# A change to a kernel

A Trainium2 kernel in raw Bass. Each change is traced through the code before it is run; then its result is given, and at the end why.

## The inputs

From the reference program:

~~~python
D_MODEL = 1024
BATCH = 1
SEQ = 256
DEPTH = 2
MIX_WIDTH = D_MODEL
GDN_HEADS = 4
GDN_HEAD_DIM = 128
GDN_WIDTH = GDN_HEADS * GDN_HEAD_DIM
GDN_CONV = 4
GDN_CHUNK = 64
NSA_HEADS = 8
NSA_KV_HEADS = 2
NSA_HEAD_DIM = 64
NSA_WIDTH = NSA_HEADS * NSA_HEAD_DIM
NSA_KV_WIDTH = NSA_KV_HEADS * NSA_HEAD_DIM
CMP_LEN = 32
CMP_STRIDE = 16
CMP_HIDDEN = 2 * NSA_HEAD_DIM
SEL_BLOCK = 64
N_SELECT = 16
WINDOW = 512
Q_BLOCK = 128
ROPE_THETA = 500000.0
ROT_DIM = NSA_HEAD_DIM // 4
D_FF = 2816
N_ADA = 9
NORM_EPS = 1e-6
IN_SIZES = (3 * GDN_WIDTH, GDN_WIDTH, GDN_HEADS, GDN_HEADS,
            NSA_WIDTH, NSA_KV_WIDTH, NSA_KV_WIDTH, NSA_KV_WIDTH,
            NSA_KV_WIDTH, NSA_KV_WIDTH, NSA_KV_WIDTH, 3 * NSA_HEADS)
IN_WIDTH = sum(IN_SIZES)
N_MIXERS = 2
N_META = 16
BLOCK = 128
EPS = 1e-6
NEG_INF = -1e30
FOX_HEADS = 16
FOX_HEAD_DIM = D_MODEL // FOX_HEADS
FOX_IN = 3 * D_MODEL + FOX_HEADS
FOX_FORGET_BIAS = 2.0
HG_HEADS = 8
HG_KEY_DIM = 128
N_GROUPS = 4
TOP_K = 2
def setup_inputs(seed=0):
    out = dict(first_inputs(seed))
    for name, value in second_inputs(seed + 1).items():
        if name != "x":
            out[name + "_2"] = value
    return out
def setup_inputs(seed=0):
    import zlib
    import numpy as np
    out = dict(_drawn_inputs(seed))
    spreads = {}
    factors = {'norm_g': 2.789,
     'gdn_norm_g': 5.031,
     'cmp_pe_k': 4.696,
     'nsa_norm_g': 4.081,
     'fox_norm_2': 3.613,
     'fox_b_f_2': 2.75,
     'fox_q_norm_2': 4.021,
     'fox_k_norm_2': 7.068,
     'hg_norm_2': 3.996,
     'hg_b_f_2': 64.0,
     'hg_lb_logits_2': 2.976,
     'hg_o_norm_2': 14.468,
     'moe_b_grp_2': 23.765,
     'moe_b_rt_2': 16.221,
     'moe_norm_2': 6.003}
    for name, (base, spread) in spreads.items():
        noise = np.random.default_rng([zlib.crc32(name.encode()), seed]).standard_normal(out[name].shape)
        drawn = base * np.exp(spread * noise) if base else spread * noise
        out[name] = jnp.asarray(drawn.astype(out[name].dtype))
    for name, factor in factors.items():
        out[name] = (out[name] * factor).astype(out[name].dtype)
    return out
~~~

## The kernel

This version passes the check below. Parts that the changes do not touch are left out, as marked.

~~~python
from contextlib import ExitStack
import numpy as np
import concourse.bass as bass
from concourse import mybir
P = 128
D = 1024
KC = D // P
T1 = 256
META = 16
T2 = T1 + META
DEPTH = 2
NADA = 9 * D // P
# ... lines 13 to 15 left out
NE = 32
W = 64
SLOTS = 2 * T2
# ... lines 19 to 24 left out
RING = 8
COLS = 256
# ... lines 27 to 38 left out
def layout(items):
    at, out = 0, {}
    for name, width in items:
        out[name] = (at, width)
        at += width
# ... lines 44 to 50 stand in the diff
                    ("moe_g", 2 * KC), ("a_log", DEPTH * GH), ("dt", DEPTH * GH), ("moe_b", DEPTH * 36),
                    ("fox_bf_row", FOXH), ("w2k", DEPTH * 64), ("w2v", DEPTH * 64), ("pek", DEPTH * 16),
                    ("pev", DEPTH * 16), ("wf", KC * FOXH), ("wr", DEPTH * KC * 36)])
def stage_list():
    out = [("ada", 0, 0, ADA_PART)]
    for l in range(DEPTH):
        out += [("ffn", l, 0), ("mix", l), ("ffn", l, 1)]
# ... lines 58 to 85 stand in the diff
            out += [("foxin", s, "pe") for s in range(12)] + [("foxout", s, "pe") for s in range(4)]
        elif st[0] == "hg":
            out += [("hgin", s, "pe") for s in range(16)] + [("hgout", s, "pe") for s in range(4)]
        elif st[0] == "moe":
            steps = [(e, h) for e in range(NE) for h in range(2)]
            out += [("egate", st[1], *steps[0], "pe"), ("eup", st[1], *steps[0], "pe")]
            for s in range(len(steps)):
                if s + 1 < len(steps):
                    out += [("egate", st[1], *steps[s + 1], "pe"), ("eup", st[1], *steps[s + 1], "pe")]
# ... lines 95 to 105 stand in the diff
            out.append(("up_done", count["up_done"] + 2))
            continue
        if s[0] in ("up", "eup"):
            name, n = "up_done", 2
# ... lines 110 to 116 stand in the diff
        out.append((name, count[name]))
# ... lines 118 to 121 left out
def stage_jobs(st):
    out = []
    if st[0] == "mix":
        out += [("qkv", c, c // 2, c % 2 * P, "act") for c in range(12)]
        out += [("z", c, 6 + c // 2, c % 2 * P, "act") for c in range(4)]
        out += [("nq", c, 8 + c // 2, c % 2 * P, "act") for c in range(4)]
        out += [("nk", 0, 10, 0, "act"), ("vc", 0, 10, P, "act")]
        for i, slab in ((1, 11), (2, 12)):
            out += [("nk", i, slab, 0, "act")] + [("vtok", (i - 1, t), slab, P, "dve") for t in range(2)]
        out += [("gba", t, 13, 0, "dve") for t in range(2)]
        out += [("cmp", c, 14 + c, 0, "act") for c in range(2)]
        out += [("out", c, 16 + c // 2, c % 2 * P, "dve") for c in range(KC)]
    elif st[0] == "fox":
        out += [("fq", c, c // 2, c % 2 * P, "dve") for c in range(2 * KC)]
        out += [("fv", (i, t), 8 + i, 0, "act") for i in range(4) for t in range(3)]
        out += [("out", c, 12 + c // 2, c % 2 * P, "dve") for c in range(KC)]
    elif st[0] == "hg":
        out += [("hq", c, c // 2, c % 2 * P, "act") for c in range(2 * KC)]
        out += [("hv", (i, t), 8 + i, 0, "act") for i in range(4) for t in range(3)]
        out += [("hgate", c, 12 + c // 2, c % 2 * P, "act") for c in range(KC)]
        out += [("out", c, 16 + c // 2, c % 2 * P, "dve") for c in range(KC)]
    return out
def job_table(stages):
    jobs, read, n = [], [], {"act": 0, "dve": 0}
    for st in stages:
# ... lines 147 to 151 left out
def x_written(stages):
    out, steps, jobs, dve_jobs, h = [("x_in", 32)], 0, 0, 0, 0
    for st in stages:
        h += KC if st[0] != "ada" else 0
        if st[0] in ("ffn", "moe"):
            steps += FFN_STEPS if st[0] == "ffn" else 2 * NE
            out.append(("y_added", KC * steps))
        elif st[0] in ("mix", "fox", "hg"):
# ... lines 160 to 223 left out
def const_pack():
# ... lines 225 to 235 left out
    lev = [((q // (2 * s) == k // (2 * s)) & (q % (2 * s) >= s) & (k % (2 * s) < s)).astype(float)
           for s in (2 ** i for i in range(LEVELS))]
    out["lev"] = np.concatenate(lev, axis=1)
    out["levT"] = np.concatenate([m.T for m in lev], axis=1)
    out["cneg"] = np.concatenate([np.where(16 * np.arange(NCMP)[None] + 31 <= t0 + q, 0.0, NEG) for t0, _ in KT1], axis=1)
    d = r % 64
# ... lines 242 to 247 stand in the diff
    plan = slab_plan(stages)
    slabs = np.zeros((len(plan), P, SLAB), np.float32)
    for i, s in enumerate(plan):
# ... lines 251 to 258 left out
class Marks:
    def __init__(self, noted=None):
        self.noted = noted
        self.seen = {}
    def put(self, engine, key):
        seen = self.seen.setdefault(engine, {})
        assert key not in seen, key
        seen[key] = len(seen) + 1
    def value(self, engine, key):
        return self.noted[engine][key] if self.noted else 1
def build(nc, ap, stages, marks):
    plan = slab_plan(stages)
    free = releases(plan)
    with ExitStack() as ctx:
        sb = lambda name, shape, dt=F32: ctx.enter_context(nc.sbuf_tensor(name, shape, dt))
# ... lines 274 to 289 left out
        cond = sb("cond", [P, KC])
        rstd = sb("rstd", [P, T2])
        acc = sb("acc", [P, 4, COLS])
        arena, arena_parts = twice("arena", [P, 21640])
        ps = ctx.enter_context(nc.psum_tensor("ps", [P, 8, 512], F32))
        col = lambda name, i=0, n=1: vec[:, VEC[name][0] + i:VEC[name][0] + i + n]
        cst = lambda name, i=0, n=P: const[:, CONST[name][0] + i:CONST[name][0] + i + n]
        ident, ones, upper = cst("ident"), cst("ones"), cst("upper")
        eps = cst("eps", 0, 1)
        def view(at, *shape, whole=arena):
# ... lines 300 to 302 left out
                return v
# ... lines 304 to 311 stand in the diff
            *(f"{n}{l}" for l in range(2) for n in ("gb_in", "gb_ps", "gb_ready", "gated", "xe_ready",
                                                    "sparse_pe", "sparse_act", "sparse_dve")))}
        slot_loaded = [sem(f"slot{i}_loaded") for i in range(RING)]
        def slab_here(eng, i):
            eng.wait_ge(slot_loaded[i % RING], 16 * (i // RING + 1))
        def slab_view(i, k=KC):
            return ring[:, i % RING, :].rearrange("p (k n) -> p k n", k=k)
# ... lines 319 to 322 left out
        block = ctx.enter_context(nc.Block())
        @block.sync
        def _(sp):
            sp.dma_start(vec[:], ap["vec"]).then_inc(s["consts"], 16)
            sp.dma_start(const[:], ap["const"]).then_inc(s["consts"], 16)
            sp.dma_start(x[:, :, META:T2], ap["xT"].rearrange("p (k n) -> p k n", k=KC)).then_inc(s["x_in"], 16)
            sp.dma_start(x[:, :, 0:META], ap["metaT"].rearrange("p (k n) -> p k n", k=KC)).then_inc(s["x_in"], 16)
            sp.dma_start(arena[:, 0:T1].bitcast(I32), ap["pos"]).then_inc(s["pos_in"], 16)
            def load(i):
                if i >= RING:
                    name, value = free[i - RING]
                    sp.wait_ge(s[name], value)
                w = slab_width(plan[i])
                sp.dma_start(ring[:, i % RING, 0:w], ap["slabs"][i, :, 0:w]).then_inc(slot_loaded[i % RING], 16)
            at, t = 0, 0
            for st in stages:
                if st[0] != "moe":
                    n = len(slab_plan([st]))
                    for i in range(at, at + n):
                        load(i)
                    at += n
                    t += FFN_STEPS if st[0] == "ffn" else 0
                    continue
                total, body = 3 * 2 * NE, 24
                trips = (total - 10) // body
                for i in range(at, at + 10):
                    load(i)
                with sp.Fori(0, trips) as it:
                    for k in range(body):
                        slot = (at + 10 + k) % RING
                        step, r = divmod(k, 3)
                        if r < 2:
                            sp.wait_ge(s["up_done"], it * 16 + 2 * (t + step + 2))
                        else:
                            sp.wait_ge(s["y_done"], it * (8 * KC) + KC * (t + step + 1))
                        src = ap["slabs"][bass.ds(it * body + (at + 10 + k), 1)].rearrange("o p c -> (o p) c")
                        sp.dma_start(ring[:, slot, :], src).then_inc(slot_loaded[slot], 16)
                for i in range(at + 10 + body * trips, at + total):
                    load(i)
                at += total
                t += 2 * NE
            name, value = x_written(stages)[-1]
            sp.wait_ge(s[name], value)
            sp.dma_start(ap["outT"].rearrange("p (k n) -> p k n", k=KC), x[:, :, META:T2]).then_inc(s["out_done"], 16)
            sp.wait_ge(s["out_done"], 16)
        def stepper(engine, l=None):
            eng = {"pe": nc.tensor, "act": nc.scalar, "dve": nc.vector}[engine]
# ... lines 370 to 373 left out
            def await_(other, *key):
                eng.wait_ge(s[name(other)], marks.value(name(other), key))
# ... lines 376 to 381 left out
        UU, PPP, LO = 0, 1024, 2048
        KCMP, HC, VCMP, CB = SMALL + 264, 11108, 11168, 11296
        VB, KBE, KD, DECT, LL, QE, TT, OT, NW, STATE, VN = (11300, 12324, 13348, 14372, 15396, 16420, 17444, 18468,
# ... lines 385 to 391 left out
        for st_ in stages:
            job_at.append(job_at[-1] + len(stage_jobs(st_)))
# ... lines 394 to 400 stand in the diff
        before = lambda q, e: sum(j[4] == e for j in jobs[:job_at[q]])
# ... lines 402 to 432 left out
        slab_at = [0]
# ... lines 434 to 444 left out
        def norm_of(st):
# ... lines 446 to 450 left out
            at = KC * st[1] if at is None else at
# ... lines 452 to 506 stand in the diff
            def w(name, value, per_trip):
# ... lines 508 to 512 left out
            def run_jobs(q, st, lo, hi, slab, job, rhs=h):
                n = T1 if st[0] == "mix" else T2
                seen = None
                for i, (kind, idx, sl, c0, _) in list(enumerate(stage_jobs(st)))[lo:hi]:
# ... lines 517 to 526 stand in the diff
                        pe.wait_ge(s[job_read[j - 4][0]], job_read[j - 4][1])
                    wt = slab_view(nth_slab(st, slab, sl))
                    if kind == "cmp":
                        wt, kc2 = slab_view(nth_slab(st, slab, sl), 16), view(KC2, 2, 2, T1)
# ... lines 531 to 537 left out
                    elif kind in ("vtok", "gba", "fv", "hv"):
# ... lines 539 to 541 left out
                        if kind == "gba":
                            wt = ring[:, nth_slab(st, slab, sl) % RING, 0:KC * 32].rearrange("p (k n) -> p k n", k=KC)
# ... lines 544 to 550 left out
                    mm.then_inc(s["proj_done"], 1)
            def gdn(q, l):
# ... lines 553 to 584 left out
                tri, uu, pp, lo = view(TT, 8, P), view(UU, 8, P), view(PPP, 8, P), view(LO, 8, P)
                for lev in range(LEVELS):
                    for t in range(2):
                        await_("dve", q, "lo", lev, t)
# ... lines 589 to 593 left out
                        for i in range(GH):
# ... lines 595 to 600 stand in the diff
                            await_("dve", q, "vb", t)
# ... lines 602 to 610 left out
                        if lev < LEVELS - 1:
                            for i in range(GH):
                                p = GH * t + i
# ... lines 614 to 619 stand in the diff
                        mm = nc.tensor.matmul(ps[:, 6 + t, i * P:(i + 1) * P], qo[:, 4 + i, t * P:(t + 1) * P],
# ... lines 621 to 728 left out
                tiles = KT1 if st[0] == "mix" else KT2
# ... lines 730 to 878 left out
            def sparse_pe(q, l, slab, t0):
                mark2, await2 = stepper("pe", l)
                steps = 2 * NE
                def up_s(k):
# ... lines 883 to 896 left out
                    mm.then_inc(s["up_done"], 2)
                def down_s(k):
# ... lines 899 to 910 left out
                    mm.then_inc(s["y_done"], KC)
# ... lines 912 to 940 left out
                for d in range(KC):
                    if d >= 4:
                        pe.wait_ge(s["y_added"], KC * (t0 + steps) - 2 * KC + 2 * (d - 3))
# ... lines 944 to 959 left out
            def dense_pe(q, l, slab, t0):
# ... lines 961 to 967 left out
                def step(k):
# ... lines 969 to 995 left out
            def norm(n_norm, n):
                for k in range(KC):
                    if k % 4 == 0:
# ... lines 999 to 1017 stand in the diff
                return nc.tensor.matmul(out, w_lo, v_hi, start=False, stop=stop)
            def up_split(t, i, n, first=False):
                for f in range(2):
# ... lines 1021 to 1023 left out
                    for j, b in ((0, 0), (1, 2)):
                        if f == 0:
                            pe.wait_ge(s["w_lo"], split_at[i + j] + 1)
                        hi, lo = hi_slab(i + j), low_view(i + j)
# ... lines 1028 to 1031 left out
                    mm.then_inc(s["up_done"], 1)
            def down_split(t, i, n, first=False):
                hi, lo = hi_slab(i, 2), low_view(i, 2)
                pe.wait_ge(s["hid_done"], 2 * t + 2)
                pe.wait_ge(s["w_lo"], split_at[i] + 1)
                for d in range(KC):
# ... lines 1038 to 1043 left out
                    mm.then_inc(s["y_done"], 1)
            def up(t, i, n, first=False):
                for f in range(2):
# ... lines 1047 to 1049 left out
                    for j, b in ((0, 0), (1, 2)):
                        if f == 0:
                            slab_in(i + j)
                        wt = slab_view(i + j)
# ... lines 1054 to 1056 left out
                    mm.then_inc(s["up_done"], 1)
            def down(t, par, i, n, first=False):
                wt = slab_view(i, 2)
                w("hid_done", 2 * t + 2, 16)
                slab_in(i)
                for d in range(KC):
                    if not (first and d < 2):
                        w("y_added", KC * t + d - 1, 8 * KC)
                    for f in range(2):
                        mm = nc.tensor.matmul(bank(4 + d % 2, n), wt[:, f, d * P:(d + 1) * P], hid[:, par, f, 0:n],
# ... lines 1067 to 1080 stand in the diff
                n_norm += 1
                n_mul += KC
                n_ready += KC if shift else 0
                if st[0] == "final":
                    continue
                pe.wait_ge(s["h_ready" if shift else "h_mul"], n_ready if shift else n_mul)
                if st[0] == "ffn":
                    pe.wait_ge(s["h_lo"], KC * (n_ffn + 1))
                    n_ffn += 1
                    up_split(t, slab, n, first=(t == 0))
                    slab += 2
                    for a in range(FFN_STEPS):
# ... lines 1093 to 1114 stand in the diff
                    await_("dve", q, "y_gdn")
# ... lines 1116 to 1151 left out
        def _(act):
# ... lines 1153 to 1156 left out
            def link(ins):
                chain[0] += 1
                ins.then_inc(s["act_chain"], 1)
                act.wait_ge(s["act_chain"], chain[0])
            def split_hi(i):
                m = split_at[i]
                slab_here(act, i)
                if m >= HI_RING:
                    name, value = free[split_slabs[m - HI_RING]]
# ... lines 1166 to 1173 stand in the diff
                    await_("dve", q, "conv", g)
# ... lines 1175 to 1211 left out
                for lev in range(LEVELS):
                    for t in range(2):
                        await_("pe", q, "p", lev, t)
                        if lev:
# ... lines 1216 to 1221 stand in the diff
                mark(nc.scalar.activation(nw, four(1), ACT.Copy, scale=-1.0), q, "nw")
                await_("pe", q, "vn", 0)
                mark(nc.scalar.copy(vn[:, 0:4], four(2)), q, "vn", 0)
# ... lines 1225 to 1264 left out
                def copy(n):
                    br, i, j = units[n]
                    _, _, vv, tiles, keys = attn_operands(st, br, i, j)
                    qn = tiles[i][1]
                    await_("pe", q, "turn", n)
                    if n >= 2:
                        await_("pe", q, "pv", n - 2)
                    for e in range(2):
                        c = 0
                        if vv[e][0][1] < P:
                            kn = vv[e][0][1]
                            ins = nc.scalar.copy(pt[0:kn, n % 2, e, 0:qn], ps[0:kn, 4 + e, 0:qn])
                            c = 1
                        if c < len(vv[e]):
                            m = len(vv[e])
                            ins = nc.scalar.copy(pt[:, n % 2, e, c * P:m * P], ps[:, 4 + e, c * P:m * P])
                    mark(ins, q, "pt", n)
# ... lines 1282 to 1293 left out
                tiles = KT1 if st[0] == "mix" else KT2
# ... lines 1295 to 1324 left out
            def value_in(q, job, i):
                idx = stage_jobs(("fox",))[i][1]
                act.wait_ge(s["proj_done"], job + i + 1)
                size = KT2[idx[1]][1]
                nc.scalar.copy(view(FV, 3, D)[0:size, idx[1], idx[0] * COLS:(idx[0] + 1) * COLS],
                               ps[0:size, (job + i) % 4, 0:COLS]).then_inc(s["proj_act"], 1)
# ... lines 1331 to 1463 left out
            def dense_act(q, l, t0):
                steps = 2 * NE
                def gates(e):
                    w(f"gb_ps{l}", e + 1, 4)
                    nc.scalar.copy(view(GBC, 2, T2)[:, e % 2], bank(6, T2)).then_inc(s[f"gb_ready{l}"], 1)
# ... lines 1469 to 1496 left out
            def norm(q, n_norm, n_h, n, shift, splits=()):
                name, value = written[q]
                act.wait_ge(s[name], value)
                for i in range(2):
                    nc.scalar.activation(sq[:, 4 * i:4 * i + 4, 0:n], x[:, 4 * i:4 * i + 4, T2 - n:T2], ACT.Square)\
                        .then_inc(s["sq_ready"], 1)
                for i in splits:
                    split_hi(i)
                act.wait_ge(s["ss_ready"], n_norm + 1)
                link(nc.scalar.activation(rstd[:, 0:n], bank(7, n), ACT.Ln, scale=1.0 / D, bias=eps))
                nc.scalar.activation(rstd[:, 0:n], rstd[:, 0:n], ACT.Exp, scale=-0.5).then_inc(s["rstd_ready"], 1)
                if shift:
                    for k in range(KC):
                        act.wait_ge(s["h_mul"], n_h + k + 1)
# ... lines 1511 to 1513 left out
                        nc.scalar.activation(h[:, k, 0:n], h[:, k, 0:n], ACT.Identity, bias=shift(k))\
                            .then_inc(s["h_ready"], 1)
# ... lines 1516 to 1518 left out
            act.wait_ge(s["consts"], 32)
            nc.scalar.activation(cond[:], col("c", 0, KC), ACT.Silu).then_inc(s["cond_ready"], 1)
            act.wait_ge(s["table_ready"], 2)
            nc.scalar.activation(sin[:], sin[:], ACT.Sin).then_inc(s["rope_ready"], 1)
            nc.scalar.activation(cos[:], cos[:], ACT.Sin).then_inc(s["rope_ready"], 1)
            t = n_norm = n_h = 0
# ... lines 1525 to 1530 stand in the diff
                norm(q, n_norm, n_h, n, shift, seq[0:2])
                n_norm += 1
                n_h += KC
                if st[0] == "ffn":
                    for i in seq[2:5]:
                        split_hi(i)
                    for u in range(2 * t, 2 * (t + FFN_STEPS)):
# ... lines 1538 to 1540 left out
                                split_hi(i)
# ... lines 1542 to 1552 stand in the diff
                        src = bank((job + i) % 4, T1)
                        if kind == "z":
                            ins = nc.scalar.activation(zs[:, idx], src, ACT.Silu)
# ... lines 1556 to 1563 left out
                    for c in range(2):
                        act.wait_ge(s["proj_done"], job + 31 + c)
# ... lines 1566 to 1589 left out
        def _(dve):
# ... lines 1591 to 1594 left out
            def link(ins):
                chain[0] += 1
                ins.then_inc(s["dve_chain"], 1)
                dve.wait_ge(s["dve_chain"], chain[0])
            def tick(ins):
                chain[0] += 1
                ins.then_inc(s["dve_chain"], 1)
                return chain[0]
            mark, await_ = stepper("dve")
            def conv(q, l):
# ... lines 1605 to 1607 left out
                for g in range(3):
                    for tap in range(4):
                        for c in range(4 * g, 4 * g + 4):
# ... lines 1611 to 1618 left out
                                                                     op0=ALU.mult, op1=ALU.add)
# ... lines 1620 to 1627 stand in the diff
                    src, xd = bank((job + first + c) % 4, n), x[:, c, T2 - n:T2]
                    if st[0] == "mix":
# ... lines 1630 to 1634 left out
            def gdn(q, l, job):
# ... lines 1636 to 1715 left out
                tri, uu, lo = view(TT, 8, P), view(UU, 8, P), view(LO, 8, P)
# ... lines 1717 to 1719 left out
                for lev in range(LEVELS):
# ... lines 1721 to 1726 left out
                        mark(nc.vector.tensor_tensor(lo[:, s4], dd[:, s4], m4, ALU.mult), q, "lo", lev, t)
# ... lines 1728 to 1738 left out
                    for t in range(2):
# ... lines 1740 to 1748 left out
                        mark(nc.vector.tensor_tensor(uu[:, s4], uu[:, s4], four(2 + t), ALU.subtract), q, "u", lev, t)
# ... lines 1750 to 1755 stand in the diff
# ... lines 1756 to 2046 left out
                def take(e):
                    at = dve.value_load(expert_at(e, trip[0]), min_val=0, max_val=SLOTS)
                    w("y_done", KC * (t0 + 2 * e + 2), 8 * KC)
                    if e:
                        w("y_added", KC * (t0 + 2 * e), 8 * KC)
                    ins = nc.vector.tensor_copy(view(YS, KC, SLOTS + W)[:, :, bass.ds(at, W)],
                                                ps[:, 4 + e % 2, :].rearrange("p (k n) -> p k n", k=KC))
                    if e < NE - 1:
                        ins.then_inc(s["y_added"], 2 * KC)
                    else:
                        mark2(ins, "ys")
# ... lines 2058 to 2092 left out
                    mark(nc.vector.tensor_scalar(r[:, 52:56], cst("iota", 0, 4)[0:size], r[:, 104:105], None,
                                                 ALU.is_equal), q, "goh", t)
# ... lines 2095 to 2137 left out
            def dense_dve(q, l, t0):
# ... lines 2139 to 2156 left out
                def step(k):
# ... lines 2158 to 2184 left out
            def norm(n_norm, n_h, n, scale, shift, out, last):
# ... lines 2186 to 2188 left out
                dve.wait_ge(s["rstd_ready"], n_norm + 1)
                for k in range(KC):
# ... lines 2191 to 2198 stand in the diff
                                        col("ada_b", l * NADA + 2 * lo, 2 * (hi - lo)), ALU.add)\
                    .then_inc(s["ada_col"], 1)
            def split_lo(i):
                dve.wait_ge(s["w_hi"], split_at[i] + 1)
                wt = slab_view(i)
                nc.vector.tensor_tensor(low_view(i), wt, hi_slab(i).bitcast(F32), ALU.subtract)\
                    .then_inc(s["w_lo"], 1)
# ... lines 2206 to 2214 left out
            def fold(l, i, n):
                dve.wait_ge(s["ada_col"], n)
# ... lines 2217 to 2223 left out
                dve.wait_ge(s["dve_chain"], v)
# ... lines 2225 to 2236 left out
            def rope_tables():
# ... lines 2238 to 2240 left out
                hi = float(np.float32(6.28125))
                mid = float(np.float32(two_pi - hi))
                lo = float(np.float32(two_pi - hi - mid))
                magic = 12582912.0
                link(nc.vector.tensor_copy(ang, pos))
                link(nc.vector.tensor_scalar(ang, ang, cst("invf", 0, 1), None, ALU.mult))
                for out, quarter in ((sin, 0.0), (cos, 0.25)):
# ... lines 2248 to 2250 left out
                    link(nc.vector.scalar_tensor_tensor(out=r, in0=whole, scalar=-hi, in1=ang, op0=ALU.mult, op1=ALU.add))
                    link(nc.vector.scalar_tensor_tensor(out=r, in0=whole, scalar=-mid, in1=r, op0=ALU.mult, op1=ALU.add))
# ... lines 2253 to 2272 stand in the diff
                if st[0] in ("ffn", "mix"):
                    fold(st[1], 1 if st[0] == "mix" else 2 * st[2], n_ada)
# ... lines 2275 to 2282 left out
                if st[0] == "ffn":
                    gate = lambda d: gate_col(st[1], 2 * st[2], d)
                    for k in range(KC):
                        dve.wait_ge(s["h_ready"], n_ready - KC + k + 1)
                        dve.wait_ge(s["h_hi"], KC * n_ffn + k + 1)
# ... lines 2288 to 2293 left out
                    for a in range(FFN_STEPS):
                        for i in seq[5 + 3 * a:8 + 3 * a]:
                            split_lo(i)
                        if a + 1 < FFN_STEPS:
# ... lines 2298 to 2310 stand in the diff
                    t += 2 * NE
                elif st[0] in ("mix", "fox", "hg"):
                    job = job_at[q]
                    if st[0] == "mix":
                        conv(q, st[1])
                        for i, (kind, idx, _, _, eng) in enumerate(stage_jobs(st)[:30]):
                            if eng == "dve":
                                dve.wait_ge(s["proj_done"], job + i + 1)
                                if kind == "vtok":
                                    ins = nc.vector.tensor_copy(view(VT, 2, 2, P)[:, idx[0], idx[1]],
                                                                bank((job + i) % 4, P))
# ... lines 2322 to 2330 stand in the diff
                    elif st[0] == "hg":
# ... lines 2332 to 2336 left out
                    first = {"mix": 32, "fox": 28, "hg": 36}[st[0]]
                    y_out(q, st, job, first, n)
def kernel(**inputs):
    import concourse.bacc as bacc
    from concourse.bass_utils import run_bass_kernel_spmd
    stages = stage_list()
    arrays = host_arrays({k: np.asarray(v) for k, v in inputs.items()}, stages)
    noted = None
    for _ in range(2):
# ... lines 2346 to 2354 left out
~~~

## The check

Each version is built for the chip and then run in the instruction-level simulator with its race detector on. The run must end, and the outputs must be finite and agree with the reference within bounds. A version can fail by a data race, a semaphore race, a deadlock, NaN or inf, wrong values, a read of memory that it has not written, or a refusal by the build. The simulator fills memory that was never written with NaN and refuses most reads of bytes that still belong to an earlier tile.

## Change 1, to the kernel above

~~~diff
--- before.py
+++ after.py
@@ -44,7 +44,7 @@
     return out, at
 CONST, NCONST = layout([("ident", P), ("ones", P), ("upper", P), ("negrow", T2), ("strict", P), ("blk64", P),
                         ("rope", P), ("lev", LEVELS * P), ("levT", LEVELS * P), ("cneg", 2 * NCMP),
-                        ("invf", 1), ("eps", 1), ("iota", SLOTS)])
+                        ("invf", 1), ("eps", 1), ("sel", 1), ("iota", SLOTS)])
 VEC, NVEC = layout([("c", KC), ("ada_b", DEPTH * NADA), ("norm_g", DEPTH * 3 * KC), ("final_g", KC),
                     ("conv", DEPTH * 4 * 12), ("gdn_g", DEPTH), ("nsa_g", DEPTH), ("fox_g", KC), ("qg", 1),
                     ("kg", 1), ("hg_g", KC), ("hg_bf", KC), ("hg_lb", 2 * KC), ("hg_og", 1),
@@ -58,28 +58,26 @@
     return out + [("final",), ("fox",), ("moe", 0), ("hg",), ("moe", 1)]
 ADA_PART = KC * 3 * P // COLS
 def ada_share(l, i, step):
-    for at, layer, first in (((0, 0), 0, ADA_PART), ((0, 1), 1, 0), ((1, 0), 1, ADA_PART)):
-        if (l, i) == at:
-            return layer, first + step, first + step + 1 + (step == FFN_STEPS - 1)
-    return 0, 0, 0
+    return (step, step + 1 + (step == FFN_STEPS - 1)) if (l, i) == (0, 0) else (0, 0)
 FFN_STEPS = F // STEP
 def slab_plan(stages):
     out = []
     for st in stages:
         if st[0] == "ada":
-            out += [("ada", st[1], s, "dve") for s in range(st[2], st[3])]
+            out += [("ada", st[1], s, "pe") for s in range(st[2], st[3])]
         elif st[0] == "ffn":
             out += [("gate", st[1], st[2], 0, "pe"), ("up", st[1], st[2], 0, "pe")]
             for s in range(FFN_STEPS):
                 if s + 1 < FFN_STEPS:
                     out += [("gate", st[1], st[2], s + 1, "pe"), ("up", st[1], st[2], s + 1, "pe")]
                 out += [("down", st[1], st[2], s, "pe")]
-                layer, lo, hi = ada_share(st[1], st[2], s)
-                out += [("ada", layer, i, "dve") for i in range(lo, hi)]
+                lo, hi = ada_share(st[1], st[2], s)
+                out += [("ada", st[1], ADA_PART + i, "pe") for i in range(lo, hi)]
         elif st[0] == "mix":
             for s in range(14):
                 out += [("mixin", st[1], s, "pe")]
-                out += [("ada", st[1], 2 * ADA_PART + s, "dve")] if s < ADA_PART else []
+                out += [("ada", st[1], 2 * ADA_PART + s, "pe")] if s < ADA_PART else []
+            out += [("ada", 1, s, "pe") for s in range(2 * ADA_PART)] if st[1] == 0 else []
             out += [("cmpw", st[1], s, "pe") for s in range(2)]
             out += [("mixout", st[1], s, "pe") for s in range(4)]
         elif st[0] == "fox":
@@ -95,11 +93,13 @@
                 out += [("edown", st[1], *steps[s], "pe")]
     return out
 def nth_slab(st, slab, n):
-    return slab + n + (min(n, ADA_PART) if st[0] == "mix" else 0)
+    if st[0] != "mix":
+        return slab + n
+    return slab + n + min(n, ADA_PART) + (2 * ADA_PART if n >= 14 and st[1] == 0 else 0)
 def slab_width(s):
     return KC * 32 if s[0] == "mixin" and s[2] == 13 else SLAB
 def releases(plan):
-    count = dict(up_done=0, y_done=0, ada_acc=0, proj_done=0)
+    count = dict(up_done=0, y_done=0, ada_rows=0, proj_done=0)
     out = []
     for s in plan:
         if s[0] in ("gate", "egate"):
@@ -110,7 +110,7 @@
         elif s[0] in ("down", "edown"):
             name, n = "y_done", KC
         elif s[0] == "ada":
-            name, n = "ada_acc", 1
+            name, n = "ada_rows", 1
         else:
             name, n = "proj_done", slab_jobs(s)
         count[name] += n
@@ -242,6 +242,7 @@
     inv = np.power(np.float32(500000.0), -(d % 8).astype(np.float32) * np.float32(2.0 / ROT))
     out["invf"] = np.where(d < ROT, inv, 0.0)[:, None]
     out["eps"] = np.full((P, 1), 1e-6)
+    out["sel"] = (r % 32 == 0)[:, None]
     out["iota"] = np.broadcast_to(np.arange(SLOTS)[None], (P, SLOTS))
     return np.ascontiguousarray(np.concatenate([np.asarray(out[n], np.float32) for n in CONST], axis=1))
 def host_arrays(a, stages):
@@ -304,8 +305,8 @@
             names = "abcd"[:len(shape)]
             return v.rearrange(f"p ({' '.join(names)}) -> p {' '.join(names)}", **dict(zip(names, shape)))
         s = {n: sem(n) for n in (
-            "consts", "x_in", "pos_in", "cond_ready", "table_ready", "act_chain", "dve_chain", "pool_chain",
-            "sq_ready", "ss_ready", "rstd_ready", "h_mul", "h_ready", "ada_acc", "ada_chain", "ada_col", "w_hi", "w_lo",
+            "consts", "x_in", "pos_in", "cond_ready", "table_ready", "act_chain", "dve_chain",
+            "sq_ready", "ss_ready", "rstd_ready", "h_mul", "h_ready", "ada_rows", "ada_acc", "ada_col", "w_hi", "w_lo",
             "h_hi", "h_lo",
             "up_done", "silu_done", "hid_done", "y_done", "y_added", "proj_done", "proj_act",
             "proj_dve", "ada_ps", "rope_ready", "out_done", "pe_step", "act_step", "dve_step",
@@ -394,7 +395,9 @@
         proj_end = lambda q: job_at[q] + 30
         def shares_of(st):
             if st[0] == "ffn":
-                return (FFN_STEPS, ADA_PART) if ada_share(*st[1:], 0)[2] else (0, 0)
+                return (1, ADA_PART) if ada_share(*st[1:], 0)[1] else (0, 0)
+            if st[0] == "mix" and st[1] == 0:
+                return 2, 3 * ADA_PART
             return (1, ADA_PART) if st[0] in ("ada", "mix") else (0, 0)
         shares_before = lambda q: sum(shares_of(r)[0] for r in stages[:q])
         ada_before = lambda q: sum(shares_of(r)[1] for r in stages[:q])
@@ -452,55 +455,6 @@
             return (T1 if st[0] == "final" else T2), (lambda k: col(name, at + k)), None
         def gate_col(l, i, k):
             return mod[:, l, (3 * i + 2) * KC + k:(3 * i + 2) * KC + k + 1]
-        def by_pool(st, n):
-            return st[0] == "ffn" or (st[0] == "ada" and n % 3 == 1)
-        def sum_slab(eng, steps, i, n):
-            slab_here(eng, i)
-            if n >= 4:
-                eng.wait_ge(s["ada_ps"], n - 3)
-            wt = slab_view(i)
-            for k in range(KC):
-                if k == 0:
-                    ins = nc.vector.tensor_scalar(acc[:, n % 4, :], wt[:, 0, :], cond[:, 0:1], None, ALU.mult)
-                else:
-                    if k == KC - 1 and n:
-                        eng.wait_ge(s["ada_acc"], n)
-                    ins = nc.vector.scalar_tensor_tensor(out=acc[:, n % 4, :], in0=wt[:, k, :], scalar=cond[:, k:k + 1],
-                                                         in1=acc[:, n % 4, :], op0=ALU.mult, op1=ALU.add)
-                if k < KC - 1:
-                    steps[0] += 1
-                    ins.then_inc(s["ada_chain"], 1)
-                    eng.wait_ge(s["ada_chain"], steps[0])
-            ins.then_inc(s["ada_acc"], 1)
-        @block.gpsimd
-        def _(pool):
-            pool.wait_ge(s["cond_ready"], 1)
-            n = done = 0
-            for q, st in enumerate(stages):
-                for i in range(slab_at[q], slab_at[q + 1]):
-                    if plan[i][0] != "ada":
-                        continue
-                    if by_pool(st, n):
-                        slab_here(pool, i)
-                        wt = slab_view(i)
-                        c = cond.rearrange("p (k n) -> p k n", n=1).to_broadcast([P, KC, COLS])
-                        ins = nc.gpsimd.tensor_tensor(wt, wt, c, ALU.mult)
-                        half = KC // 2
-                        while half:
-                            ins.then_inc(s["pool_chain"], 1)
-                            done += 1
-                            pool.wait_ge(s["pool_chain"], done)
-                            if half > 1:
-                                out = wt[:, 0:half]
-                            else:
-                                pool.wait_ge(s["ada_acc"], n)
-                                if n >= 4:
-                                    pool.wait_ge(s["ada_ps"], n - 3)
-                                out = acc[:, n % 4:n % 4 + 1]
-                            ins = nc.gpsimd.tensor_tensor(out, wt[:, 0:half], wt[:, half:2 * half], ALU.add)
-                            half //= 2
-                        ins.then_inc(s["ada_acc"], 1)
-                    n += 1
         @block.tensor
         def _(pe):
             trip = [None]
@@ -517,10 +471,10 @@
                     j = job + i
                     b = j % 4
                     if sl != seen:
-                        if st[0] == "mix" and 3 <= sl < 14:
-                            if sl == 3:
-                                pe.wait_ge(s["ada_col"], shares_before(q))
-                            ada_cols(ada_before(q) + sl - 3, sl - 3)
+                        if st[0] == "mix" and 1 <= sl < 13:
+                            ada_slot(slab + 2 * sl - 1, ada_before(q) + sl - 1, sl - 1, shares_before(q))
+                        elif st[0] == "mix" and sl == 13:
+                            ada_cols(ada_before(q) + ADA_PART - 1, ADA_PART - 1)
                         slab_here(pe, nth_slab(st, slab, sl))
                         seen = sl
                     if j >= 4:
@@ -595,6 +549,7 @@
                             p = GH * t + i
                             mm = nc.tensor.matmul(ps[:, t, i * P:(i + 1) * P], lo[:, p], uu[:, p], start=True, stop=True)
                         mark(mm, q, "p", lev, t)
+                    ada_level(q, l, 4 * lev, 4 * lev + 1)
                     for t in range(2):
                         await_("act", q, "p", lev, t)
                         if lev == 0:
@@ -614,6 +569,9 @@
                                 mm = nc.tensor.matmul(ps[:, 4 + t, i * P:(i + 1) * P], pp[:, p], tri[:, p],
                                                       start=True, stop=True)
                             mark(mm, q, "tp", lev, t)
+                    ada_level(q, l, 4 * lev + 1, 4 * lev + 4)
+                if l == 0:
+                    pe.wait_ge(s["ada_col"], shares_before(q) + 2)
                 for t in range(2):
                     await_("dve", q, "l", t)
                     for i in range(GH):
@@ -999,19 +957,34 @@
                         pe.wait_ge(s["sq_ready"], 2 * n_norm + k // 4 + 1)
                     mm = nc.tensor.matmul(bank(7, n), ones, sq[:, k, 0:n], start=(k == 0), stop=(k == KC - 1))
                 mm.then_inc(s["ss_ready"], 1)
+            def ada_rows(i, n, b):
+                slab_here(pe, i)
+                if n:
+                    pe.wait_ge(s["ada_acc"], n)
+                wt = slab_view(i)
+                for k in range(KC):
+                    strip = slice(32 * (k % 4), 32 * (k % 4) + 32)
+                    mm = nc.tensor.matmul(ps[strip, b, 0:COLS], cond[:, k:k + 1].to_broadcast([P, 32]), wt[:, k],
+                                          start=(k < 4), stop=(k >= 4))
+                mm.then_inc(s["ada_rows"], 1)
             def ada_cols(n, j):
                 pe.wait_ge(s["ada_acc"], n + 1)
                 for f in range(2):
                     mm = nc.tensor.matmul(ps[:, 6, 300 + 2 * j + f:301 + 2 * j + f], acc[:, n % 4, f * P:(f + 1) * P],
-                                          ones[:, 0:1], start=True, stop=True)
+                                          cst("sel", 0, 1), start=True, stop=True)
                 mm.then_inc(s["ada_ps"], 1)
-            def share_cols(st, step, n, m):
-                _, lo, hi = ada_share(st[1], st[2], step)
-                if hi > lo:
-                    pe.wait_ge(s["ada_col"], m)
-                    for j in range(hi - lo):
-                        ada_cols(n + j, j)
-                return n + hi - lo, m + (hi > lo)
+            def ada_slot(i, n, j, taken, b=7):
+                if j:
+                    ada_cols(n - 1, j - 1)
+                elif taken:
+                    pe.wait_ge(s["ada_col"], taken)
+                ada_rows(i, n, b)
+            def ada_level(q, l, lo, hi):
+                if l == 0:
+                    for j in range(lo, min(hi, 2 * ADA_PART)):
+                        ada_slot(slab_at[q] + 26 + j, ada_before(q) + ADA_PART + j, j, shares_before(q) + 1)
+                    if lo <= 2 * ADA_PART < hi:
+                        ada_cols(ada_before(q) + 3 * ADA_PART - 1, 2 * ADA_PART - 1)
             def thirds(out, w_hi, w_lo, v_hi, v_lo, start, stop):
                 nc.tensor.matmul(out, w_hi, v_hi, start=start, stop=False)
                 nc.tensor.matmul(out, w_hi, v_lo, start=False, stop=False)
@@ -1067,14 +1040,13 @@
                                               start=(f == 0), stop=(f == 1))
                     mm.then_inc(s["y_done"], 1)
             pe.wait_ge(s["consts"], 32)
-            slab = t = n_norm = n_ada = n_share = n_mul = n_ready = n_ffn = 0
+            slab = t = n_norm = n_mul = n_ready = n_ffn = 0
             for q, st in enumerate(stages):
                 slab = slab_at[q]
                 if st[0] == "ada":
-                    for a in range(st[2], st[3]):
-                        ada_cols(n_ada, a - st[2])
-                        n_ada += 1
-                    n_share += 1
+                    for a in range(ADA_PART):
+                        ada_slot(slab + a, a, a, 0, 4 + a % 2)
+                    ada_cols(ADA_PART - 1, ADA_PART - 1)
                     continue
                 n, _, shift = norm_of(st)
                 norm(n_norm, n)
@@ -1093,22 +1065,23 @@
                         if a + 1 < FFN_STEPS:
                             up_split(t + 1, slab, n)
                             slab += 2
-                        if a:
-                            n_ada, n_share = share_cols(st, a - 1, n_ada, n_share)
+                        if a and hi:
+                            ada_slot(share, ada_before(q) + a - 1, a - 1, shares_before(q))
                         down_split(t, slab, n, first=(t == 0))
                         t += 1
-                        _, lo, hi = ada_share(st[1], st[2], a)
+                        lo, hi = ada_share(st[1], st[2], a)
+                        share = slab + 1
                         slab += 1 + hi - lo
-                    n_ada, n_share = share_cols(st, FFN_STEPS - 1, n_ada, n_share)
+                    if hi:
+                        for j in range(lo, hi):
+                            ada_slot(share + j - lo, ada_before(q) + j, j, shares_before(q))
+                        ada_cols(ada_before(q) + ADA_PART - 1, ADA_PART - 1)
                 elif st[0] == "mix":
                     job = job_at[q]
                     run_jobs(q, st, 0, 30, slab, job)
                     pe.wait_ge(s["proj_act"], act_before(q) + 24)
                     pe.wait_ge(s["proj_dve"], dve_before(q) + 6)
-                    ada_cols(n_ada + ADA_PART - 1, ADA_PART - 1)
-                    n_ada += ADA_PART
-                    n_share += 1
-                    pe.wait_ge(s["ada_col"], n_share)
+                    pe.wait_ge(s["ada_col"], shares_before(q) + 1)
                     nsa_rope(q, st[1])
                     await_("dve", q, "roped", 3)
                     gdn(q, st[1])
@@ -1166,8 +1139,11 @@
                     act.wait_ge(s[name], value)
                 nc.scalar.copy(hi_slab(i), slab_view(i)).then_inc(s["w_hi"], 1)
             mark, await_ = stepper("act")
-            def take(j):
-                act.wait_ge(s["proj_done"], j + 1)
+            def take_rows(n, b=7):
+                act.wait_ge(s["ada_rows"], n + 1)
+                if n >= 4:
+                    act.wait_ge(s["ada_ps"], n - 3)
+                nc.scalar.copy(acc[:, n % 4, :], ps[:, b, 0:COLS]).then_inc(s["ada_acc"], 1)
             def gdn(q, l):
                 qi, qo = view(QI, 12, T1 + 3), view(QO, 12, T1)
                 for g in range(3):
@@ -1216,6 +1192,9 @@
                             await_("pe", q, "tp", lev - 1, t)
                         mark(nc.scalar.copy(pp[:, 4 * t:4 * t + 4], ps[:, t, :].rearrange("p (a n) -> p a n", a=4)),
                              q, "p", lev, t)
+                    if l == 0:
+                        for j in range(4 * lev, min(4 * lev + 4, 2 * ADA_PART)):
+                            take_rows(ada_before(q) + ADA_PART + j)
                 four = lambda b: ps[:, b, :].rearrange("p (a n) -> p a n", a=4)
                 nw, vn, st1, ot = view(NW, 4, P), hid_v, view(STATE, 4, P), view(OT, 4, T1)
                 await_("pe", q, "w")
@@ -1525,6 +1504,8 @@
             for q, st in enumerate(stages):
                 slab = slab_at[q]
                 if st[0] == "ada":
+                    for a in range(ADA_PART):
+                        take_rows(a, 4 + a % 2)
                     continue
                 n, scale, shift = norm_of(st)
                 seq = split_seq(q, st)
@@ -1542,11 +1523,22 @@
                         if u >= 2:
                             act.wait_ge(s["hid_done"], u - 1)
                         silu(u, u % 2, n)
+                        a = u // 2 - t
+                        if u % 2 and a >= 2 and ada_share(st[1], st[2], a)[1]:
+                            take_rows(ada_before(q) + a - 2)
+                    if ada_share(st[1], st[2], 0)[1]:
+                        for j in range(FFN_STEPS - 2, ADA_PART):
+                            take_rows(ada_before(q) + j)
                     t += FFN_STEPS
                 elif st[0] == "mix":
                     job = job_at[q]
                     qi, zs, nqk = view(QI, 12, T1 + 3), view(ZS, 4, T1), view(NQK, 7, T1)
-                    for i, (kind, idx, _, _, eng) in enumerate(stage_jobs(st)[:30]):
+                    seen = 0
+                    for i, (kind, idx, sl, _, eng) in enumerate(stage_jobs(st)[:30]):
+                        if sl != seen:
+                            seen = sl
+                            if sl < 13:
+                                take_rows(ada_before(q) + sl - 1)
                         if eng != "act":
                             continue
                         act.wait_ge(s["proj_done"], job + i + 1)
@@ -1620,8 +1612,6 @@
                             if tap < 3:
                                 mark(ins, q, "tap", tap, c)
                     mark(ins, q, "conv", g)
-                    for j in range(4 * g, 4 * g + 4):
-                        ada_sum(slab_at[q] + 2 * j + 1, ada_before(q) + j)
             def y_out(q, st, job, first, n):
                 for c in range(KC):
                     dve.wait_ge(s["proj_done"], job + first + c + 1)
@@ -1750,6 +1740,8 @@
                         if lev < LEVELS - 1:
                             mark(nc.vector.tensor_tensor(tri[:, s4], tri[:, s4], four(4 + t), ALU.subtract),
                                  q, "t", lev, t)
+                if l == 0:
+                    ada_col(1, 0, 2 * ADA_PART, ada_before(q) + 3 * ADA_PART)
                 att = view(ATT, 8, P)
                 for t in range(2):
                     s4 = slice(4 * t, 4 * t + 4)
@@ -2191,8 +2183,6 @@
                     ins = nc.vector.scalar_tensor_tensor(out=out[:, k], in0=x[:, k, T2 - n:T2], scalar=scale(k),
                                                          in1=rstd[:, 0:n], op0=ALU.mult, op1=ALU.mult)
                     ins.then_inc(s["h_mul"], 1)
-            def ada_sum(i, n):
-                sum_slab(dve, ada_steps, i, n)
             def ada_col(l, lo, hi, slabs):
                 dve.wait_ge(s["ada_ps"], slabs)
                 nc.vector.tensor_tensor(mod[:, l, 2 * lo:2 * hi], ps[:, 6, 300:300 + 2 * (hi - lo)],
@@ -2253,20 +2243,15 @@
                     link(nc.vector.scalar_tensor_tensor(out=r, in0=whole, scalar=-lo, in1=r, op0=ALU.mult, op1=ALU.add))
                     link(nc.vector.tensor_scalar(r, r, quarter * two_pi, 3.1415925, ALU.add, ALU.min))
                     nc.vector.tensor_scalar(out[:], r, -3.1415925, None, ALU.max).then_inc(s["table_ready"], 1)
-            ada_steps = [0]
             dve.wait_ge(s["consts"], 32)
             dve.wait_ge(s["pos_in"], 16)
             rope_tables()
             dve.wait_ge(s["cond_ready"], 1)
             dve.wait_ge(s["x_in"], 32)
-            t = n_norm = n_ada = n_h = n_ready = ada_slabs = n_ffn = 0
+            t = n_norm = n_ada = n_h = n_ready = n_ffn = 0
             for q, st in enumerate(stages):
                 if st[0] == "ada":
-                    for a in range(st[2], st[3]):
-                        if not by_pool(st, ada_slabs):
-                            ada_sum(slab_at[q] + a - st[2], ada_slabs)
-                        ada_slabs += 1
-                    ada_col(st[1], st[2], st[3], ada_slabs)
+                    ada_col(st[1], st[2], st[3], ADA_PART)
                     n_ada += 1
                     continue
                 n, scale, shift = norm_of(st)
@@ -2298,13 +2283,8 @@
                             hidden_split(t + 1, n)
                         y_add(t, n, gate, first=(t == 0))
                         t += 1
-                        layer, lo, hi = ada_share(st[1], st[2], a)
-                        if a and hi > lo:
-                            ada_col(layer, lo - 1, lo, ada_slabs)
-                            n_ada += 1
-                        ada_slabs += hi - lo
-                    if hi > lo:
-                        ada_col(layer, lo, hi, ada_slabs)
+                    if ada_share(st[1], st[2], 0)[1]:
+                        ada_col(st[1], ADA_PART, 2 * ADA_PART, ada_before(q) + ADA_PART)
                         n_ada += 1
                 elif st[0] == "moe":
                     moe_dve(q, st[1], t)
@@ -2322,9 +2302,8 @@
                                 else:
                                     ins = nc.vector.tensor_copy(view(SMALL, 2, 32)[:, idx], bank((job + i) % 4, 32))
                                 ins.then_inc(s["proj_dve"], 1)
-                        ada_slabs += ADA_PART
-                        ada_col(st[1], 2 * ADA_PART, 3 * ADA_PART, ada_slabs)
-                        n_ada += 1
+                        ada_col(st[1], 2 * ADA_PART, 3 * ADA_PART, ada_before(q) + ADA_PART)
+                        n_ada += shares_of(st)[0]
                         nsa_rope(q, st[1])
                         gdn(q, st[1], job)
                         attention(q, st)
~~~

### Trace

1. Hunks in order.
- `CONST` gains `("sel", 1)`. `const_pack` fills it with `(r % 32 == 0)[:, None]`.
- `ada_share`, `slab_plan` and `nth_slab`: ada slabs become "pe". Layer 1's first 24 slabs move into mix 0, at offsets 26 to 49.
- `releases`: ada slabs are released by `ada_rows`.
- Semaphores: `pool_chain` and `ada_chain` go, `ada_rows` comes.
- `shares_of`: ffn (0,0) gives (1, 12), mix 0 gives (2, 36), ada and mix 1 give (1, 12).
- `by_pool`, `sum_slab` and the whole gpsimd block go.
- `run_jobs`: `ada_slot` at slabs 1 to 12, `ada_cols` at 13.
- PE `gdn`: `ada_level` twice per level, plus a wait on `ada_col`.
- New PE helpers `ada_rows`, `ada_slot` and `ada_level` use bank 7 (4 and 5 in the ada stage), bank 6 columns 300 and up, `cond`, `ring` and `acc`.
- PE main loop: the ada, ffn and mix branches.
- ACT: `take_rows` copies a bank into `acc` and increments `ada_acc`; it is called in all three stages.
- DVE: `ada_sum` goes, and the `ada_col` calls are regrouped.

2. Is `sel` right? `d = r % 64` and `np.where(...)[:, None]` make `r` one-dimensional, so `sel` is [128, 1] with ones at partitions 0, 32, 64 and 96. `ada_rows` puts the partial sum for k%4 in each 32-partition strip, repeated on its 32 rows. `ada_cols` contracts `acc` with `sel` and so adds four partials once each. All eight k are covered, and the arithmetic closes.

3. Are the strip matmuls legal? The output is `ps[strip, b, 0:COLS]`, 32 partitions by 256 fp32 (1 KiB, inside one bank), starting at 0, 32, 64 or 96. k=0..3 use start, one per strip; k=4..7 accumulate. The Trainium skill's PSUM page gives the zero region as bank by written quadrant, so the start for strip 1 leaves strip 0's bits alone. The stationary operand steps 0 over 32 columns, with its partitions in dim 0. Every one of the 128 rows that ACT copies is written.

4. Slab indices. ADA_PART is 8·3·128/256 = 12, and FFN_STEPS is 2816/256 = 11 if STEP is 256. For step 10 `ada_share` gives (10, 12), so 12 slabs in all. In mix, ada s sits at 2s+1, and `slab + 2 * sl - 1` gives 1, 3, ... 23 for sl 1 to 12. Mixin 13 is at 13+12 = 25, and the 24 extra slabs start at 26. `nth_slab` for 14 gives 14+12+24 = 50, which matches.

5. Ordinals. Stages take ada 0-11, ffn (0,0) 12-23, mix 0 24-59 and mix 1 60-71. `releases` counts `ada_rows` in plan order and PE increments it in the same order. `take_rows(n)` waits for n+1.

6. Can the ffn interleaving deadlock? PE runs up(0), up(1), down(0), up(2), rows(12), down(1), up(3), then `ada_cols(12)`, which waits for `ada_acc` 13. ACT makes that copy after silu unit 5, which needs up(2) and `hid_done` 4; both come from work already issued. Middle trip a=5: rows 16 follows cols 15, whose copy follows silu of step 5, and up(5) came one trip earlier. Last trip a=10: slot 9 waits for take 8, made after silu of step 10; then down(10), slots 10 and 11, and the final cols. ACT then takes 9, 10 and 11. No cycle appears among the printed waits. `split_hi`'s exact place inside the loop is left out.

7. Is `acc` overwritten too soon? `take_rows` for n≥4 waits for `ada_ps` n-3, so cols n-4 has finished. At n=12 it waits for 9, and cols 8 read slot 0 as its ninth increment. Closed.

8. Bank 7 against `norm`: PE starts rows after `h_ready`, itself behind ACT's Ln of bank 7, and the last `ada_cols` waits for the last copy before the next norm. Bank 6: slot 0 waits for `ada_col` to reach `taken` (1 in ffn, 2 in mix 0, 3 in the gdn of mix 0). Columns run to 300+47, inside 512.

9. gdn levels in mix 0. Level 0 runs slot 0, then 1 to 3; level 3 runs 12, then 13 to 15; level 5 runs 20, then 21 to 23. The last cols needs `lo <= 24 < hi`, met by the call (24, 25) at level 6. LEVELS is on a left-out line; 128-wide tiles suggest 7. ACT takes four after the copies of each of levels 0 to 5, and PE waits only for earlier takes. Whatever used banks 6 and 7 before level 0 is left out.

10. Now the removed waits. The gpsimd block opened with `pool.wait_ge(s["cond_ready"], 1)`, and DVE still has `dve.wait_ge(s["cond_ready"], 1)`. Those were the engines that read `cond`. Which engine reads it now? PE does: `nc.tensor.matmul(ps[strip, b, 0:COLS], cond[:, k:k + 1].to_broadcast([P, 32]), wt[:, k], ...)`. The writer is ACT: `nc.scalar.activation(cond[:], col("c", 0, KC), ACT.Silu).then_inc(s["cond_ready"], 1)`.

11. What does PE wait for before its first read? The main code is `pe.wait_ge(s["consts"], 32)`, then q=0 is the ada stage. `ada_slot(slab + 0, 0, 0, 0, 4)` has j=0 and `taken`=0, so it adds no wait. `ada_rows(0, 0, 4)` calls `slab_here(pe, 0)`, which waits for `slot_loaded[0]` ≥ 16. `if n:` is false. The matmul follows.

12. Does either wait imply the Silu? `consts` comes from two DMAs and is itself what ACT waits for, so ACT's write and PE's read both lie after it, side by side. Slab 0 is loaded by sync with `i >= RING` false, so that load waits for nothing computed. The chain through `ada_acc` starts only at n=1, when ACT's first `take_rows` follows its Silu. So the reads of `cond` for n=0 have no ordering after the write.

13. Could a left-out line supply it? The helpers `ada_rows`, `ada_slot` and `slab_here` are printed in full, as is the start of the PE main loop, and the diff adds no `cond_ready` wait for PE. In the old code PE reached `cond` only through `acc`, behind `ada_acc`, so it had no need for one. The Trainium skill's architecture page says engines run in parallel and synchronise only through semaphores.

14. What would the run see? ACT's Silu over eight columns probably ends before slab 0 lands, so the value is likely already present; this would be an unordered pair, rather than a NaN read. On a schedule where PE is faster it would read `cond` before it is written.

15. Remaining places: DVE's `n_ada += shares_of(st)[0]` makes 4 after mix 0 (1+1+2), matching the `ada_col` calls. `ada_col(1, 0, 24, ...)` fills `mod[:, 1, 0:48]` before ffn (1,0) folds it.

16. Weighing: the strips, indices, ring and banks close as far as printed. The one fault is certain on every schedule as missing ordering, and it is met at the first ada matmul: TensorE reads `cond` while nothing orders it after ScalarE's write. The race detector should report it as a data race on SBUF.

Verdict before the run: it fails with a data race (chance of passing: 6 in 100).

### Result

The version failed with a data race.

~~~text
RaceCondition: Single-core race (core 0)
READ(cond) without proper synchronization with prior op WRITE(cond) which is Activation instruction #1, but this READ is only synchronized with Activation instructions through #0.
Prior Instruction I-19634 : ACT Activation wait:S[consts]>=32 out=[dt.float32@cond_set:[[8, 128], [1, 8]]] in=[dt.float32@vectors_set:[[1495, 128], [1, 8]], 0, 1, 0] func=ActivationFunctionType.Silu  update:S[cond_ready]++1
Current Instruction I-1186 :  PE Matmult wait:S[slot0_loaded]>=16 out=[dt.float32@ps_set+2048:[[4096, 32], [1, 256]]] in=[dt.float32@ring_set:[[16384, 128], [1, 256]], dt.float32@cond_set:[[8, 128], [0, 32]]] start_tensor_calc=True stop_tensor_calc=False tile_size=(128, 32) tile_position=(0, 0) 
~~~

## Trying a fix

Steps 10 to 13 found this fault. The message's write is ACT's Silu into `cond` with `cond_ready`++1; its read is PE's first strip matmul of slab 0 into bank 4 (`ps_set+2048`), which waits only for `slot0_loaded` >= 16. PE needs `cond_ready` once, before its stage loop, ahead of every `ada_rows`.

~~~diff
--- before.py
+++ after.py
@@ -1041,4 +1041,5 @@
                     mm.then_inc(s["y_done"], 1)
             pe.wait_ge(s["consts"], 32)
+            pe.wait_ge(s["cond_ready"], 1)
             slab = t = n_norm = n_mul = n_ready = n_ffn = 0
             for q, st in enumerate(stages):
~~~

The wait puts every read of `cond` on PE after the only printed write. ACT's Silu needs only `consts`, so no cycle arises, and the count 1 matches its single increment. The remaining risk is a second fault that the first one hid: the reuse of banks 6 and 7 in mix 0 or around the gdn levels rests on left-out lines, as does the ring order against `split_hi`. Chance of passing: 66 in 100.

The patched version passed the check.

The patched version passed, though not run on a chip. The wait cures the fault and gives up no overlap: the first stage opens with `ada_rows`, which needs `cond` anyway.

## Why change 1 failed

The deciding rule is the Trainium skill's architecture overview: engines run in parallel and synchronise only through semaphores, and unsynchronised access to one memory is a real hazard.

Before the change the Pool block and DVE read `cond`, each behind its own `cond_ready` wait, and PE met it only through `acc` after `ada_acc`. A chip could multiply by a stale `cond`; how often was not measured.

The trace in hindsight. The trace's forecast was right. Steps 10 to 12 decided it: they started from the two `cond_ready` waits, Pool's, which was removed, and DVE's, which stays, found the new reader PE, and tested both waits that PE passes before its first read.

Step 14's timing, that the Silu "probably ends before slab 0 lands", is a guess and not run.

Step 4 assumed a STEP of 256. Step 9 assumed that LEVELS is 7 and left earlier use of banks 6 and 7 open. The pass of the patched version settles those doubts for the check only, since the repair adds one wait and alters no index, bank or level.

To carry over. When a change moves a computation to another engine, list every operand that engine now reads directly, and find for each what orders the first read after its writer: a wait on the writer's semaphore, or a chain of other waits that implies it. Waits that stood before the old engines' reads are a good place to start, since each may now be owed by the new engine.
